# A change to a kernel

A Trainium2 kernel in Tile. Each change is traced through the code before it is run; then its result is given, and at the end why.

## The inputs

From the reference program:

~~~python
D_MODEL = 1024
BATCH = 1
SEQ = 512
DEPTH = 2
GRID_W = 64
CTX_LEN = 256
HEAD_DIM = 64
MIX_GROUP_WIDTH = D_MODEL // 2
ROPE_THETA = 10000.0
BLOCK_Q = 128
NORM_EPS = 1e-6
NEG_INF = -1e30
MLP_HIDDEN = 4 * D_MODEL
A_HEADS = MIX_GROUP_WIDTH // HEAD_DIM
A_KV_HEADS = A_HEADS // 4
B_HEADS = MIX_GROUP_WIDTH // HEAD_DIM
B_WIDTH = B_HEADS * HEAD_DIM
B_DECAY_LORA = 64
B_AAA_LORA = 64
B_GATE_LORA = 128
B_GN_EPS = 64e-5
B_IN = 3 * B_WIDTH + 2 * B_DECAY_LORA + 2 * B_AAA_LORA + B_GATE_LORA
C_HEADS = MIX_GROUP_WIDTH // HEAD_DIM
C_KV_HEADS = C_HEADS // 4
WINDOW = 128
D_HEAD_DIM = 64
D_HEADS = MIX_GROUP_WIDTH // D_HEAD_DIM
D_INNER = D_HEADS * D_HEAD_DIM
D_GROUPS = 2
D_STATE = 128
D_CONV = 5
D_XBC = D_INNER + 2 * D_GROUPS * D_STATE
CHUNK = 128
N_EVEN = (DEPTH + 1) // 2
N_ODD = DEPTH // 2
AB_SIZES = (A_HEADS * HEAD_DIM, A_KV_HEADS * HEAD_DIM, A_KV_HEADS * HEAD_DIM, B_IN)
AB_IN = sum(AB_SIZES)
CD_IN = sum(CD_SIZES)
F32 = jnp.float32
~~~

The reference program's inputs, by name, type and shape:

~~~text
x: float32 [1, 512, 1024]
c: float32 [1, 1024]
ctx: float32 [1, 256, 1024]
c_ctx: float32 [1024]
w_mod: float32 [2, 1024, 6144]
b_mod: float32 [2, 6144]
norm_mix: float32 [2, 1024]
norm_mlp: float32 [2, 1024]
w_out: float32 [2, 1024, 1024]
mlp_w1: float32 [2, 1024, 4096]
mlp_w2: float32 [2, 4096, 1024]
final_norm: float32 [1024]
ab_w_in: float32 [1, 1024, 2688]
a_q_norm: float32 [1, 64]
a_k_norm: float32 [1, 64]
b_mu_prev: float32 [1, 1920]
b_mu_next: float32 [1, 1920]
b_w0: float32 [1, 2, 512]
b_w2: float32 [1, 2, 64, 512]
b_a0: float32 [1, 2, 512]
b_a2: float32 [1, 2, 64, 512]
b_g2: float32 [1, 128, 512]
b_k_k: float32 [1, 512]
b_k_a: float32 [1, 512]
b_r_k: float32 [1, 8, 64]
b_ln_w: float32 [1, 512]
b_ln_b: float32 [1, 512]
cd_w_in: float32 [1, 1024, 2320]
c_sink: float32 [1, 8]
d_conv_w: float32 [1, 5, 1024]
d_conv_b: float32 [1, 1024]
d_dt_bias: float32 [1, 2, 8]
d_A_log: float32 [1, 2, 8]
d_D: float32 [1, 8]
d_norm_w: float32 [1, 512]
~~~

## The kernel

This version passes the check below. Parts that the changes do not touch are left out, as marked.

~~~python
import math
from contextlib import ExitStack
import numpy as np
import concourse.bass as bass
import concourse.tile as tile
from concourse import mybir
from concourse._compat import with_exitstack
F32 = mybir.dt.float32
F32R = mybir.dt.float32r
AF = mybir.ActivationFunctionType
ALU = mybir.AluOpType
AX = mybir.AxisListType
PSUM = bass.MemoryType.PSUM
DRAM = bass.MemoryType.DRAM
P = 128
D = 1024
KT = 8
NCTX = 256
NLAT = 512
NT = NCTX + NLAT
NTT = NT // P
# ... lines 22 to 25 left out
C = 32
NCH = NT // C
NB = NT // 64
WINDOW = 128
CTX_SEG = (0, NCTX, 1)
LAT_SEG = (NCTX, NLAT, 0)
HALVES = (slice(0, 64), slice(64, 128))
# ... lines 33 to 39 left out
class Cols:
    def __init__(self):
        self.at, self.parts, self.n = {}, [], 0
# ... lines 43 to 45 left out
        self.at[name] = (self.n, a.shape[1])
# ... lines 47 to 49 left out
        return np.ascontiguousarray(np.concatenate(self.parts, axis=1))
# ... lines 51 to 60 left out
    same = (p[:, None] // 64 == p[None, :] // 64).astype(f)
# ... lines 62 to 76 left out
    head, slot = p // 64, (p // 32) % 2
# ... lines 78 to 96 left out
def parameters(i):
# ... lines 98 to 103 left out
    c.add("kn", np.concatenate([i["a_k_norm"][0]] * 2))
    c.add("mup", feat(i["b_mu_prev"][0]))
    c.add("mun", feat(i["b_mu_next"][0]))
    c.add("w0", feat(i["b_w0"][0]))
    c.add("a0", feat(i["b_a0"][0]))
    c.add("kkw", feat(i["b_k_k"][0]))
    c.add("ka", feat(i["b_k_a"][0]))
    c.add("rk", feat(i["b_r_k"][0].reshape(-1)))
    c.add("lnw", feat(i["b_ln_w"][0]))
    c.add("lnb", feat(i["b_ln_b"][0]))
# ... lines 114 to 118 left out
    def rows(a):
        return np.broadcast_to(np.asarray(a).reshape(1, -1), (P, np.asarray(a).size))
    c.add("sink", rows(i["c_sink"][0]))
    c.add("dtb", rows(i["d_dt_bias"][0]))
    c.add("alog", rows(i["d_A_log"][0]))
    c.add("dskip", rows(i["d_D"][0]))
    return c
QPERM = np.concatenate([np.concatenate([np.arange(64) + 64 * h, np.arange(64) + 64 * (h + 4)]) for h in range(4)])
YPERM = np.arange(512).reshape(2, 2, 2, 64).transpose(0, 2, 1, 3).reshape(-1)
# ... lines 128 to 130 left out
def pack(i):
    i = {k: np.asarray(v) for k, v in i.items()}
# ... lines 133 to 137 left out
    o["lora"] = np.stack([i["b_w2"][0].reshape(P, 512), i["b_a2"][0].reshape(P, 512), i["b_g2"][0]])
# ... lines 139 to 146 left out
    o["win0"] = tiles_k(w[:, np.concatenate(cols)])
# ... lines 148 to 151 left out
    o["windt"] = np.ascontiguousarray(w[:, 2304:].reshape(KT, P, 16).transpose(1, 0, 2).reshape(P, KT * 16))
    rows = [np.concatenate([QPERM, 512 + n]) for n in (YPERM, np.arange(512))]
    o["wout"] = np.stack([tiles_k(i["w_out"][l][rows[l]]) for l in range(2)])
    o["w1"] = np.stack([tiles_k(i["mlp_w1"][l]) for l in range(2)])
# ... lines 156 to 162 stand in the diff
    V, A, G, T = nc.vector, nc.scalar, nc.gpsimd, nc.tensor
    def pool(name, bufs=1, space=bass.MemoryType.SB, stack=ctx, side="left"):
        waits = "pool" if space == DRAM else "tile"
        return stack.enter_context(tc.tile_pool(name=name, bufs=bufs, space=space, side=side, reuse_waits=waits))
    uid = [0]
    def u(s):
        uid[0] += 1
        return f"{s}_{uid[0]}"
# ... lines 171 to 177 left out
    def K(name, a=0, n=None):
        s, w = cc.at[name]
        return cst[:, s + a:s + (w if n is None else a + n)]
    def Q(name, a=0, n=None):
        s, w = pc.at[name]
        return par[:, s + a:s + (w if n is None else a + n)]
    ident, ones = K("ident"), K("ones")
    banks = {}
    def psum_pool(stack, side="left", **tags):
        for tag, v in tags.items():
            banks[tag] = v if isinstance(v, str) else (pool(u(f"ps_{tag}"), 1, PSUM, stack, side),) + v + (tag,)
    def psum(tag, name):
        if isinstance(banks[tag], str):
            tag = banks[tag]
        v = banks[tag]
        if isinstance(v, list):
            v.append(v.pop(0))
            v = v[0]
        p, bufs, n, tag = v
        return p.tile([P, 512 * n], F32, tag=tag, name=u(name), bufs=bufs)
    def split(hi, lo, src, lo_eng=None):
        A.activation(out=hi, in_=src, func=AF.Copy)
        (lo_eng or V).tensor_tensor(out=lo, in0=src, in1=hi.bitcast(F32), op=ALU.subtract)
    def weight(src, n=1024, pool=None):
        raw = wp.tile([P, 1024], F32, tag="wraw", name=u("wraw"), bufs=3)[:, 0:n]
        nc.sync.dma_start(raw, src)
        hi = (pool or wp).tile([P, 1024], F32R, tag="whi", name=u("whi"), bufs=3 if pool else 2)[:, 0:n]
# ... lines 205 to 212 stand in the diff
            for j, k in enumerate(ks):
                for ps, (wh, wl), w0 in items:
# ... lines 215 to 221 stand in the diff
        V.tensor_scalar(out=out, in0=tmp, scalar1=1.0, scalar2=0.5, op0=ALU.add, op1=ALU.mult)
    mhalf = cp.tile([P, 48], F32, name="mhalf")
    V.memset(mhalf, -0.5)
    def rsqrt(out, in_, scale, eps, n):
        V.tensor_scalar(out=out, in0=in_, scalar1=scale, scalar2=eps, op0=ALU.mult, op1=ALU.add)
        G.tensor_tensor(out=out, in0=out, in1=mhalf[:, 0:n], op=ALU.pow)
    modp = pool("mod")
    modT = modp.tile([P, 2, 48, 2], F32, name="modT")
    cs = modp.tile([P, KT, 32], F32, name="cs")
    V.memset(cs, 0.0)
    csg = modp.tile([P, KT * 2], F32, name="csg")
# ... lines 233 to 240 stand in the diff
                    wm = wp.tile([P, 1024], F32, tag="wraw", name=u("wmod"), bufs=3)
                    nc.sync.dma_start(wm, t["wmod"][3 * l + j - 1, k, n])
                for m in range(2):
                    r, c = 64 * n + 32 * m, slice(512 * m, 512 * m + 512)
                    if small is not None:
                        half = small.tile([P, 512], F32, tag="wm", name=u("wmod"), bufs=2)
                        nc.sync.dma_start(half, t["wmod"][3 * l + j - 1, k, n][:, c])
                    T.matmul(ps[r:r + 32, :], lhsT=cs[:, k, :], rhs=wm[:, c] if small is None else half,
                             start=k == 0, stop=k == KT - 1, tile_position=(0, r))
            yield
        if small is None:
            rows = wp.tile([P, 1024], F32, tag="wraw", name=u("mrows"), bufs=3)[:, 0:512]
# ... lines 253 to 259 stand in the diff
            out=modT[:, l, 16 * j:16 * j + 16, :].rearrange("p (n b) v -> p n b v", b=4),
            in0=pt.rearrange("p (b n r) -> p n b r", b=4, n=4)[:, :, :, 0:2],
            in1=Q("bmod", 48 * l + 16 * j, 16).rearrange("p (n b) -> p n b", b=4).unsqueeze(3).to_broadcast([P, 4, 4, 2]),
            op=ALU.add)
    def first_modulation(q, np_):
        ps = psum("mod", "mod")
        for kp in range(KT // 2):
            wm = np_.tile([P, 1024], F32, tag="wm", name=u("wmod"), bufs=6)
            nc.sync.dma_start(wm, t["wmod0"][q, kp])
            for j in range(2):
                k = 2 * kp + j
                for r in range(4):
                    T.matmul(ps[32 * r:32 * r + 32, 0:P], lhsT=cs[:, k, :], rhs=wm[:, 512 * j + P * r:512 * j + P * r + P],
                             start=k == 0, stop=k == KT - 1, tile_position=(0, 32 * r))
        rows = np_.tile([P, P], F32, tag="mrows", name=u("mrows"), bufs=2)
        V.tensor_copy(out=rows, in_=ps[:, 0:P])
        pt = psum("s", "modt")
        T.transpose(pt[:, 0:P], rows, ident)
        ks = slice(2 * q, 2 * q + 2)
        V.tensor_tensor(out=modT[:, 0, 0:16, :].rearrange("p (s k) v -> p s k v", s=2)[:, :, ks],
                        in0=pt[:, 0:P].rearrange("p (s k r) -> p s k r", s=2, k=2)[:, :, :, 0:2],
                        in1=Q("bmod", 0, 16).rearrange("p (s k) -> p s k", s=2)[:, :, ks].unsqueeze(3).to_broadcast([P, 2, 2, 2]),
                        op=ALU.add)
    def steps(*gens):
        for g in gens:
            for _ in g:
                yield
    def advance(gen):
        next(gen, None)
    def norm_scale(l, which, wname, a=None, k=0, n=KT):
        if a is None:
            a = modp.tile([P, KT, 2], F32, name=u("nscale"))
        V.scalar_tensor_tensor(out=a[:, k:k + n], in0=modT[:, l, 8 * which + k:8 * which + k + n, :], scalar=1.0,
                               in1=Q(wname, 8 * l + k, n).unsqueeze(2).to_broadcast([P, n, 2]),
                               op0=ALU.add, op1=ALU.mult)
        return a
    def mod(l, which, k, v):
        return modT[:, l, 8 * which + k, v:v + 1]
    onesr = cp.tile([P, P], F32R, name="onesr")
    V.tensor_copy(out=onesr, in_=ones)
    def add_squares(np_, acc, x, k, s, eng=G):
        ts = slice(s[0], s[0] + s[1])
        if k == 0:
            A.activation(out=acc[:, ts], in_=x[:, k, ts], func=AF.Square)
            return
        sq = np_.tile([P, NT], F32, tag="nsq", name=u("nsq"), bufs=2)
        A.activation(out=sq[:, ts], in_=x[:, k, ts], func=AF.Square)
        (V if k == KT - 1 else eng).tensor_tensor(out=acc[:, ts], in0=acc[:, ts], in1=sq[:, ts], op=ALU.add)
    def rms_rows(np_, acc, s, tag):
# ... lines 309 to 317 left out
        for j in (0, 1):
            V.tensor_tensor(out=dg[:, j, 0:n, :], in0=ident.unsqueeze(1).to_broadcast([P, n, P]),
                            in1=rr[j].bitcast(F32).unsqueeze(2).to_broadcast([P, n, P]), op=ALU.mult)
        bc = psum(tag, "nbc")[:, 0:n * P]
        for j in (0, 1):
            T.matmul(bc, lhsT=onesr, rhs=dg[:, j, 0:n, :], start=j == 0, stop=j == 1)
        return bc
    def norm_tile(np_, x, bc, a, l, shift, hh, hl, s, k, eng):
        ts = slice(s[0], s[0] + s[1])
        y = np_.tile([P, NT], F32, tag="ny", name=u("ny"), bufs=2)[:, ts]
        V.scalar_tensor_tensor(out=y, in0=x[:, k, ts], scalar=a[:, k, s[2]:s[2] + 1], in1=bc, op0=ALU.mult, op1=ALU.mult)
        A.activation(out=hh[:, k, ts], in_=y, func=AF.Identity, bias=mod(l, shift, k, s[2]))
        if eng is V:
            V.scalar_tensor_tensor(out=hl[:, k, ts], in0=y, scalar=mod(l, shift, k, s[2]),
                                   in1=hh[:, k, ts].bitcast(F32), op0=ALU.add, op1=ALU.subtract)
        else:
            G.tensor_scalar(out=y, in0=y, scalar1=mod(l, shift, k, s[2]), scalar2=None, op0=ALU.add)
            G.tensor_tensor(out=hl[:, k, ts], in0=y, in1=hh[:, k, ts].bitcast(F32), op=ALU.subtract)
    def norm_mod(np_, x, acc, a, l, shift, hh, hl, s, tag):
# ... lines 337 to 343 stand in the diff
    arD = [dr.tile([NTT, P, 4, 256], F32, name=f"arD{d}") for d in (0, 1)]
    kbD = [dr.tile([NTT, P, 4, 256], F32, name=f"kbD{d}") for d in (0, 1)]
    vD = dr.tile([NT, 2, 4, 64], F32, name="vD")
    g1D = dr.tile([4, P, NT], F32, name="g1D")
    g2D = dr.tile([4, P, NT], F32, name="g2D")
    oD = dr.tile([KT, P, NT], F32, name="oD")
    ttD = dr.tile([3, P, 1024], F32, name="ttD")
    rwp = pool("rwkv", stack=s0)
# ... lines 352 to 358 stand in the diff
        muc = rwp.tile([P, 15], F32, name="muc")
        V.tensor_tensor(out=muc, in0=Q("mup"), in1=Q("mun"), op=ALU.add)
        V.tensor_scalar(out=muc, in0=muc, scalar1=-1.0, scalar2=1.0, op0=ALU.mult, op1=ALU.add)
        with ExitStack() as sx:
            xp = pool("x0", stack=sx)
            x0 = xp.tile([P, KT, NT], F32, name="x0")
            with tc.high_priority():
                for k in range(KT):
                    (nc.sync if k % 2 else nc.scalar).dma_start(x0[:, k, :], t["x"][:, k * NT:(k + 1) * NT])
                acc = xp.tile([P, NT], F32, name="acc0")
                for k in range(KT):
                    for s in SEGS:
                        add_squares(xp, acc, x0, k, s, V)
                rb = xp.tile([P, NT], F32, name="rb")
                for s, tag in zip(SEGS, ("s", "l")):
                    A.activation(out=rb[:, s[0]:s[0] + s[1]], in_=rms_rows(xp, acc, s, tag), func=AF.Copy)
            a0 = modp.tile([P, KT, 2], F32, name="nscale")
            items = []
            for q in range(4):
                with tc.high_priority():
                    first_modulation(q, xp)
                    norm_scale(0, 1, "nmix", a0, 2 * q, 2)
                    for k in (2 * q, 2 * q + 1):
# ... lines 382 to 388 stand in the diff
                    nc.sync.dma_start(cst[:, 256:cc.n], t["const"][:, 256:cc.n])
            lead = [i[0] for i in items]
        ap = pool("a", stack=sa)
        aq = pool("a_last", stack=sa)
        lor = ap.tile([P, 3, 512], F32, name="lor")
        nc.scalar.dma_start(lor, t["lora"].rearrange("a p n -> p a n"))
        LORA = {"w2": lor[:, 0], "a2": lor[:, 1], "g2": lor[:, 2]}
        scan = ap.tile([P, 256], F32, name="scan")
        G.memset(scan, 1.0)
        G.memset(scan[:, ::C], 0.0)
        wah = ap.tile([P, 2, 8], F32, name="wah")
        for n, nm in enumerate(("w0", "a0")):
            V.tensor_scalar(out=wah[:, n], in0=Q(nm), scalar1=0.5, scalar2=None, op0=ALU.mult)
# ... lines 402 to 440 stand in the diff
        with tc.high_priority():
            wd = shifted(0, "wd", 1, lead[0], True)
        with tc.high_priority():
            ad = shifted(1, "ad", 1, lead[1])
            gd = shifted(2, "gd", 1, lead[2])
        A.activation(out=wd, in_=wd, func=AF.Tanh)
# ... lines 447 to 457 stand in the diff
        def load_k(p):
            k = shifted(3 + 3 * p, "fk", 2)
            sq = temp("sq")
            A.activation(out=sq, in_=k, func=AF.Square, scale=Q("kkw", p, 1))
            kps = psum("s", "kksum")
            token_sums(kps, 0, sq)
            kr = aq.tile([P, 12], F32, tag="kr", name=u("kr"), bufs=2)
# ... lines 465 to 490 stand in the diff
            V.tensor_tensor(out=a, in0=a, in1=kk, op=ALU.mult)
            kd.append(kd_)
            for n in range(0, NT, 256):
                V.tensor_tensor_scan(sg[:, n:n + 256], scan, sg[:, n:n + 256], 0.0, ALU.mult, ALU.add)
            e = ap.tile([P, NCH, C + 1], F32, tag="e", name=u("e"), bufs=2)
            ei = ap.tile([P, NCH, C + 1], F32, tag="ei", name=u("ei"), bufs=1)
            G.memset(e[:, :, 0:1], 1.0)
            G.memset(ei[:, :, 0:1], 1.0)
            A.activation(out=e[:, :, 1:C + 1], in_=ch(sg), func=AF.Exp, scale=-DECAY)
            A.activation(out=ei[:, :, 1:C + 1], in_=ch(sg), func=AF.Exp, scale=DECAY)
            A.activation(out=DD[d][:, p, :], in_=e[:, :, C], func=AF.Copy)
            ar = ap.tile([P, NCH, 2, C], F32, tag="ar", name=u("ar"), bufs=2)
            kb = ap.tile([P, NCH, 2, C], F32, tag="kb", name=u("kb"), bufs=2)
            inc, exc = slice(1, C + 1), slice(0, C)
# ... lines 505 to 509 left out
            V.tensor_tensor(out=ar[:, :, 1, :], in0=ch(kk), in1=fa_, op=ALU.mult)
            G.tensor_tensor(out=kb[:, :, d, :], in0=ch(kd_), in1=fb_, op=ALU.mult)
            V.tensor_tensor(out=kb[:, :, 1 - d, :], in0=ch(a), in1=fb_, op=ALU.mult)
            nc.sync.dma_start(arD[d][:, :, p, :].rearrange("i q c -> q i c"),
                                ar.rearrange("q (i c) s t -> q i (c s t)", i=NTT))
            nc.sync.dma_start(kbD[d][:, :, p, :].rearrange("i q c -> q i c"),
                                kb.rearrange("q (i c) s t -> q i (c s t)", i=NTT))
            mats.append((d, ar, kb))
        def tail(p, kd):
            r, v = rs_[p], vs[p]
            V.tensor_tensor(out=kd[0], in0=kd[0], in1=kd[1], op=ALU.add)
# ... lines 521 to 541 stand in the diff
            G.memset(n, 0.0)
            G.memset(n.rearrange("p a b -> p (a b)")[:, ::33], 1.0)
            tmp = aq.tile([P, 256], F32, tag="it", name=u("it"), bufs=1)
# ... lines 545 to 584 stand in the diff
            rsqrt(rr, sums[:, 0:12], 1.0 / 64, EPS, 12)
            lat = dst[:, NCTX:NT]
            pr = psum("l", "rot")[:, 0:512]
            T.matmul(pr, lhsT=K("perm"), rhs=lat, start=True, stop=True)
            rs = temp("rs")[:, 0:NLAT]
            V.tensor_tensor(out=rs, in0=pr, in1=K("sin"), op=ALU.mult)
            V.tensor_tensor(out=lat, in0=lat, in1=K("cos"), op=ALU.mult)
# ... lines 592 to 614 stand in the diff
        for p in range(4):
            kd, mats = [], []
            body(p, 0, kd, mats)
            if p < 3:
                load_k(p + 1)
            body(p, 1, kd, mats)
# ... lines 621 to 623 left out
            tail(p, kd)
            if p < 3:
                load_v(p + 1)
            for f in fillers[p]:
                f()
        for _ in mods:
            pass
    with ExitStack() as sb:
        psum_pool(sb, sc=(1, 2), pt=(2, 1), po=(1, 1), ch=(1, 1), zy=(2, 1))
        tp = pool("attention", stack=sb, side="right")
# ... lines 634 to 637 left out
        vtok = tp.tile([P, NTT, P], F32, name="vtok")
        nc.sync.dma_start(vtok, vaD)
        for g in (0, 1):
            kraw = wp.tile([P, 1024], F32R, tag="whi", name=u("kraw"), bufs=2)[:, 0:NT].bitcast(F32)
# ... lines 642 to 651 left out
        for n in range(3):
            G.memset(kbd[n], 0.0)
            V.tensor_tensor(out=ari[n].rearrange("p a c n -> p (a c) n")[:, :, 64:128], in0=ident[:, 0:64].unsqueeze(1).to_broadcast([P, 8, 64]),
                            in1=ident[:, 64:128].unsqueeze(1).to_broadcast([P, 8, 64]), op=ALU.add)
# ... lines 656 to 669 left out
        yacc = bp.tile([P, NTT, 2, 4, 64], F32, name="yacc")
        seen = set()
        turn = [0]
        def prepare(b):
# ... lines 674 to 693 left out
            def run():
                zks = {}
                for d in (0, 1):
# ... lines 697 to 703 left out
                    for m in (0, 1):
# ... lines 705 to 709 left out
                        pv = ps.rearrange("p (n x) -> p n x", x=P)
# ... lines 711 to 779 left out
        def outputs(state, win, j, vu):
            blk, ars, zs, _ = win
# ... lines 782 to 789 left out
            for d in (0, 1):
                i, c1, c = blk[d] // 2, blk[d] % 2, 1 - j if d else j
                dst = yacc[HALVES[c], i, c1].rearrange("p a e -> p (a e)")
                src = py[HALVES[d], 0:256]
# ... lines 794 to 806 left out
        def finish(tiles, ggs):
# ... lines 808 to 810 left out
            for j, i in enumerate(tiles):
# ... lines 812 to 815 left out
                sq = bp.tile([P, 8, 64], F32, tag="ysq", name=u("ysq"), bufs=1)
# ... lines 817 to 822 left out
            for j, i in enumerate(tiles):
# ... lines 824 to 826 left out
                pt = psum("zy", "yt")
# ... lines 828 to 839 left out
        def attend(qi, keys):
            kt0, kt1 = keys
            c0, c1 = 256 + P * kt0, 256 + P * kt1
            po = psum("po", "po")
            qr = wp.tile([P, 1024], F32R, tag="whi", name=u("qr"), bufs=2).bitcast(F32).rearrange("p (g j c) -> p g j c", g=2, j=4)
            for g in (0, 1):
                for o in HALVES:
                    nc.sync.dma_start(qr[o, g], qD[0:4, HALVES[g], P * qi:P * qi + P].rearrange("j q c -> q j c"))
            qs = wp.tile([P, 1024], F32R, tag="wlo", name=u("qs"), bufs=2).rearrange("p (g j c) -> p g j c", g=2, j=4)
            A.activation(out=qs, in_=qr, func=AF.Copy)
            V.tensor_tensor(out=qs[64:128], in0=qr[64:128], in1=qs[64:128].bitcast(F32), op=ALU.subtract)
            for g in (0, 1):
                r = HALVES[g]
                prob = []
                for j in range(4):
                    ps = psum("sc", "sc")
                    for s in SEGS:
                        if s[0] >= P * kt1:
                            continue
                        for m, kx in enumerate((kh, kl)):
                            T.matmul(ps[:, cols2(s)], lhsT=qs[:, g, j, :], rhs=kx[:, g, s[0]:s[0] + s[1]], start=m == 0, stop=m == 1)
                    st = tp.tile([P, 4], F32, tag="st", name=u("st"), bufs=6)
                    V.tensor_reduce(out=st[:, 0:1], in_=ps[:, c0:c1], op=ALU.max, axis=AX.X)
                    sc = sq8[:, qi, 2 * j + g:2 * j + g + 1]
                    V.tensor_scalar(out=st[:, 1:2], in0=st[:, 0:1], scalar1=sc, scalar2=-1.0, op0=ALU.mult, op1=ALU.mult)
                    pr = tp.tile([P, NT], F32, tag="prob", name=u("prob"), bufs=5)
                    pv = pr[:, 0:c1 - c0]
                    A.activation(out=pv, in_=ps[:, c0:c1], func=AF.Exp, scale=sc, bias=st[:, 1:2], accum_out=st[:, 2:3])
                    V.reciprocal(out=st[:, 3:4], in_=st[:, 2:3])
                    V.tensor_scalar(out=pv, in0=pv, scalar1=st[:, 3:4], scalar2=None, op0=ALU.mult)
                    prob.append(pr)
                    yield
                for kt in range(kt0, kt1):
                    pt = psum("pt", "pt")
                    for j in range(4):
                        T.transpose(pt[:, P * j:P * j + P], prob[j][:, P * (kt - kt0):P * (kt - kt0) + P], ident)
                    pts = tp.tile([P, 512], F32, tag="pts", name=u("pts"), bufs=2)
                    if kt % 2:
                        V.tensor_copy(out=pts, in_=pt)
                    else:
                        A.activation(out=pts, in_=pt, func=AF.Copy)
                    T.matmul(po[r, :], lhsT=vtok[:, kt, r], rhs=pts, start=kt == kt0, stop=kt == kt1 - 1, tile_position=(0, 64 * g))
                    yield
            o = tp.tile([P, 4, P], F32, tag="oa", name=u("oa"), bufs=1)
            A.activation(out=o.rearrange("p a c -> p (a c)"), in_=po, func=AF.Copy)
            nc.scalar.dma_start(oD[0:4, :, P * qi:P * qi + P].rearrange("a q c -> q a c"), o)
        def state_mixing(fill):
            state = None
            done = iter(())
            win, todo = prepare(0)
            for _ in todo:
                pass
            for b in range(NB):
                cur = win
# ... lines 894 to 896 left out
                if b < NB - 1:
                    win, todo = prepare(b + 1)
                for j in (0, 1):
                    with tc.high_priority():
                        vu, new = step(state, 2 * b + j, cur, j)
                    advance(fill)
                    outputs(state, cur, j, vu)
                    advance(fill)
                    state = new
                    for _ in range(3):
                        advance(todo)
                        advance(fill)
                    advance(done)
                if tiles:
# ... lines 911 to 917 stand in the diff
        for _ in attention:
            pass
    s0.close()
    xlp = pool("xlat", side="right")
    xl = xlp.tile([P, KT, NLAT], F32, name="xl")
    xc = xlp.tile([P, KT, NCTX], F32, name="xc")
# ... lines 924 to 927 left out
    class Stream:
        def __getitem__(self, ix):
            p, k, ts = ix
            if ts.start < NCTX:
                assert ts.stop <= NCTX
                return xc[p, k, ts]
            return xl[p, k, slice(ts.start - NCTX, ts.stop - NCTX)]
    x = Stream()
    class Latent:
        def __init__(self, t):
            self.t = t
        def __getitem__(self, ix):
            p, k, ts = ix
            return self.t[p, k, slice(ts.start - NCTX, ts.stop - NCTX)]
    def update(l, which, x, ps, m, segs):
        for s in segs:
            xs = x[:, m, s[0]:s[0] + s[1]]
            V.scalar_tensor_tensor(out=xs, in0=ps[:, cols2(s)], scalar=mod(l, which, m, s[2]), in1=xs, op0=ALU.mult, op1=ALU.add)
    def output_projection(l, x, half, pair, segs, then=None):
        for m in range(KT):
            w = weight(t["wout"][l, m][:, 512 * half:512 * half + 512], 512)
# ... lines 949 to 953 left out
    def load_o(mp, pair, half, segs):
        for s in segs:
            ts = slice(s[0], s[0] + s[1])
            for k in range(4):
                o = mp.tile([P, NT], F32, tag="relu", name=u("oload"), bufs=2)[:, 0:s[1]]
                nc.sync.dma_start(o, oD[4 * half + k][:, ts])
                split(pair[0][:, k, ts], pair[1][:, k, ts], o)
    def mlp(mp, md, l, x, segs, hh, hl, parts, square, then, side=iter(())):
        t0, t1 = segs[0][0], segs[-1][0] + segs[-1][1]
        ts = slice(t0, t1)
        for g in range(MLPG):
            dh, dl = dpair(md, g)
            for js in ((0, 1), (2,), (3,)) if g == 0 else ((0,), (1,), (2,), (3,)):
                items = []
                for j in js:
                    items.append((psum("w", "m1"), weight(t["w1"][l, 4 * g + j]), 0))
                    advance(side)
                product(items, hh, hl, range(KT), [(s,) for s in parts] if len(js) > 1 else (segs,))
                for j, it in zip(js, items):
                    r = mp.tile([P, NT], F32, tag="relu", name=u("relu"), bufs=2)
                    A.activation(out=r[:, ts], in_=it[0][:, 256 + t0:256 + t1], func=AF.Relu)
                    A.activation(out=r[:, ts], in_=r[:, ts], func=AF.Square)
                    split(dh[:, j, ts], dl[:, j, ts], r[:, ts])
            last = g == MLPG - 1
            for part in [(s,) for s in parts] if last else (segs,):
# ... lines 979 to 992 left out
    with ExitStack() as sc:
        psum_pool(sc, w=(3, 2), s=(1, 1), mod=(1, 1))
# ... lines 995 to 1002 left out
        scale = norm_scale(0, 4, "nmlp")
# ... lines 1004 to 1010 left out
        mods = steps(*(modulation(1, j) for j in range(3)))
# ... lines 1012 to 1025 left out
    with ExitStack() as sh:
        psum_pool(sh, w=(2, 2), l="pt", s="pt")
        sp = pool("l1", stack=sh)
        def temp(name):
            return sp.tile([P, NT], F32, tag="temp", name=u(name), bufs=3)
        def project(segs, *ns):
            items = [(psum("w", "win"), weight(t["win1"][n]), 0) for n in ns]
# ... lines 1033 to 1035 left out
        V.tensor_scalar(out=cw[:, 0:40], in0=Q("convw"), scalar1=0.5, scalar2=None, op0=ALU.mult)
        V.tensor_scalar(out=cw[:, 40:48], in0=Q("convb"), scalar1=0.5, scalar2=None, op0=ALU.mult)
        def conv(n, segs, dst):
# ... lines 1039 to 1049 left out
            sg = temp("sig")
            A.activation(out=sg[:, t0:t1], in_=f[:, t0:t1], func=AF.Tanh)
            V.scalar_tensor_tensor(out=dst, in0=sg[:, t0:t1], scalar=1.0, in1=f[:, t0:t1], op0=ALU.add, op1=ALU.mult)
        def to_tokens(src, dst, tag="l"):
# ... lines 1054 to 1063 left out
        def rotary1(dst, ps):
            raw = temp("rraw")
# ... lines 1066 to 1072 left out
        pk, pv = project(SEGS, 8, 9)
        kf1 = temp("kf1")
        A.activation(out=kf1[:, 0:NCTX], in_=pk[:, 256:512], func=AF.Copy)
# ... lines 1076 to 1082 left out
        A.activation(out=vr, in_=pv[:, 256:1024], func=AF.Copy)
# ... lines 1084 to 1096 left out
        ps = psum("w", "dt")
# ... lines 1098 to 1103 left out
        V.tensor_copy(out=dr_[0:16], in_=ps[0:16, 256:1024])
        pt = psum("s", "dtT")
# ... lines 1106 to 1108 left out
        def small(name):
# ... lines 1110 to 1113 left out
        V.tensor_tensor(out=dt, in0=pt[:, 0:96].rearrange("p (i c) -> p i c", c=16), in1=rows6("dtb"), op=ALU.add)
        A.activation(out=w1, in_=dt, func=AF.Abs)
        A.activation(out=w1, in_=w1, func=AF.Exp, scale=-1.0)
        V.tensor_scalar(out=w2_, in0=w1, scalar1=2.0, scalar2=None, op0=ALU.add)
        V.reciprocal(out=w2_, in_=w2_)
        V.tensor_tensor(out=w1, in0=w1, in1=w2_, op=ALU.mult)
        V.tensor_tensor(out=w2_, in0=w1, in1=w1, op=ALU.mult)
        V.tensor_scalar(out=w3, in0=w2_, scalar1=2.0 / 17, scalar2=None, op0=ALU.mult)
        for n in (15, 13, 11, 9, 7, 5, 3):
            V.scalar_tensor_tensor(out=w3, in0=w3, scalar=2.0 / n, in1=w2_, op0=ALU.add, op1=ALU.mult)
        V.scalar_tensor_tensor(out=w3, in0=w3, scalar=2.0, in1=w1, op0=ALU.add, op1=ALU.mult)
        V.scalar_tensor_tensor(out=dt, in0=dt, scalar=0.0, in1=w3, op0=ALU.max, op1=ALU.add)
        am = sp.tile([P, 16], F32, name="am")
        A.activation(out=am, in_=Q("alog"), func=AF.Exp)
        V.tensor_scalar(out=am, in0=am, scalar1=-1.0, scalar2=None, op0=ALU.mult)
        V.tensor_tensor(out=dta, in0=dt, in1=am.unsqueeze(1).to_broadcast(N6), op=ALU.mult)
        pt = psum("s", "acs")
# ... lines 1131 to 1137 left out
        V.tensor_scalar(out=nacs, in0=acs, scalar1=-1.0, scalar2=None, op0=ALU.mult)
        A.activation(out=eacs, in_=acs, func=AF.Exp)
        A.activation(out=cdec, in_=sums[:, 2], func=AF.Exp)
        V.tensor_tensor(out=wst, in0=sums[:, 2], in1=acs, op=ALU.subtract)
        A.activation(out=wst, in_=wst, func=AF.Exp)
        V.tensor_tensor(out=wst, in0=wst, in1=dt, op=ALU.mult)
        def attend1(qi):
# ... lines 1145 to 1147 left out
            po = psum("po", "po")
            for g in (0, 1):
                r = slice(64 * g, 64 * g + 64)
                prob = []
                for j in range(4):
# ... lines 1153 to 1168 left out
                    pv = pr[:, 0:256 + P * n]
# ... lines 1170 to 1176 left out
                for m, kt in enumerate(kts):
                    pt = psum("pt", "pt")
# ... lines 1179 to 1188 left out
            pv = po.rearrange("p (a c) -> p a c", c=P)
            A.activation(out=oh, in_=pv, func=AF.Copy)
            V.tensor_tensor(out=ol, in0=pv, in1=oh.bitcast(F32), op=ALU.subtract)
        attention = steps(*(attend1(qi) for qi in range(2, NTT)))
# ... lines 1193 to 1196 left out
        def project_z(half):
            ps = psum("w", "z")
            for n in (0, 1):
                wh, wl = weight(t["winz"][half, n])
                for i in range(4):
                    ts = slice(NCTX + P * i, NCTX + P * i + P)
# ... lines 1203 to 1228 left out
    with ExitStack() as si:
        hps.close()
        psum_pool(si, yd=(1, 1), ss=(2, 1), pt2=(1, 1))
# ... lines 1232 to 1259 left out
        def own(i):
            ts = slice(P * (i - 2), P * (i - 2) + P)
# ... lines 1262 to 1295 left out
        def rest(i):
            ts = slice(P * (i - 2), P * (i - 2) + P)
            y = ys[i]
            for d in (0, 1):
                po = psum("ss", "yo")
# ... lines 1301 to 1308 left out
            for g in (0, 1):
                sq = sp.tile([P, 256], F32, tag="gsq", name=u("gsq"), bufs=1)
# ... lines 1311 to 1315 left out
            pt = psum("ss", "yT")
# ... lines 1317 to 1329 left out
        todo, before = states(), iter(())
# ... lines 1331 to 1338 left out
        for _ in before:
            go(1)
        for _ in attention:
            pass
    with ExitStack() as so:
        psum_pool(so, w2=(1, 2))
# ... lines 1345 to 1347 left out
    with ExitStack() as se:
        psum_pool(se, s=(1, 1), mod=(1, 1), w=(3, 2))
# ... lines 1350 to 1355 left out
        scale = norm_scale(1, 4, "nmlp")
# ... lines 1357 to 1360 left out
        def to_out(s):
            ts = slice(s[0] - NCTX, s[0] - NCTX + s[1])
            bc = rms_rows(mp, acc, s, "s" if s[0] == NCTX else "mod")
# ... lines 1364 to 1384 left out
~~~

## The check

Each version is built for the chip and then run in the instruction-level simulator with its race detector on. The run must end, and the outputs must be finite and agree with the reference within bounds. A version can fail by a data race, a semaphore race, a deadlock, NaN or inf, wrong values, a read of memory that it has not written, or a refusal by the build. The simulator fills memory that was never written with NaN and refuses most reads of bytes that still belong to an earlier tile. Tile gives a tile its slot at its first write; tiles of one tag take their slots in the order in which the code first writes them, while other ready work may be reordered; a deadlock over slots is found when the kernel is built.

## Change 1, to the kernel above

~~~diff
--- before.py
+++ after.py
@@ -156,7 +156,11 @@
     w2 = i["mlp_w2"].reshape(2, MLPG, 4, P, 4, 2, P)
     o["w2"] = np.ascontiguousarray(w2.transpose(0, 1, 4, 3, 5, 2, 6).reshape(2, MLPG, 4, P, 1024))
     return o
-MODS = [0]*3+[1]*20
+INVS = 'GVV'
+FILL = '[[],[q_[3]],[q_[2]],[aqk,avv,q_[0],q_[1]]]'
+AMODS = [1,2]
+BMODS = []
+MODS = [0]*6+[1]*4+[2]*11
 @with_exitstack
 def tile_trunk(ctx: ExitStack, tc: tile.TileContext, t: dict, out, cc: Cols, pc: Cols):
     nc = tc.nc
@@ -205,8 +209,18 @@
         lo = (pool or wp).tile([P, 1024], F32R, tag="wlo", name=u("wlo"), bufs=3 if pool else 2)[:, 0:n]
         split(hi, lo, raw)
         return hi, lo
+    SEGS = (CTX_SEG, LAT_SEG)
     def cols2(seg):
         return slice(256 + seg[0], 256 + seg[0] + seg[1])
+    class Split:
+        def __init__(self, tag, name):
+            self.parts = {s[0]: psum(tag, name)[:, 0:s[1]] for s in SEGS}
+        def __call__(self, s):
+            return self.parts[s[0]]
+    def part(ps, s):
+        return ps(s) if isinstance(ps, Split) else ps[:, cols2(s)]
+    def tokens(s):
+        return slice(s[0], s[0] + s[1])
     def product(items, xh, xl, ks, segs, first=True, last=True, k0=0):
         n = len(ks)
         for sg in segs:
@@ -215,7 +229,7 @@
                     c = slice(w0 + 128 * (k0 + j), w0 + 128 * (k0 + j + 1))
                     for q, (a, b) in enumerate(((wh, xh), (wh, xl), (wl, xh))):
                         for s in sg:
-                            T.matmul(ps[:, cols2(s)], lhsT=a[:, c], rhs=b[:, k, s[0]:s[0] + s[1]],
+                            T.matmul(part(ps, s), lhsT=a[:, c], rhs=b[:, k, s[0]:s[0] + s[1]],
                                      start=first and j == 0 and q == 0, stop=last and j == n - 1 and q == 2)
     def sigmoid(out, in_, tmp, halfbias=None):
         A.activation(out=tmp, in_=in_, func=AF.Tanh, scale=0.5, **({} if halfbias is None else {"bias": halfbias}))
@@ -233,8 +247,8 @@
     sigmoid(csg, Q("cv"), csg)
     V.tensor_tensor(out=cs[:, :, 0:2], in0=Q("cv").rearrange("p (k v) -> p k v", v=2),
                     in1=csg.rearrange("p (k v) -> p k v", v=2), op=ALU.mult)
-    def modulation(l, j, small=None):
-        ps = psum("mod", "mod")
+    def modulation(l, j, small=None, tags=("mod", "s")):
+        ps = psum(tags[0], "mod")
         for k in range(KT):
             for n in range(2):
                 if small is None:
@@ -253,7 +267,7 @@
         else:
             rows = small.tile([P, 512], F32, tag="wm", name=u("mrows"), bufs=2)
         V.tensor_copy(out=rows, in_=ps)
-        pt = psum("s", "modt")
+        pt = psum(tags[1], "modt")
         for b in range(4):
             T.transpose(pt[:, 128 * b:128 * b + 128], rows[:, 128 * b:128 * b + 128], ident)
         V.tensor_tensor(
@@ -337,7 +351,6 @@
         bc = rms_rows(np_, acc, s, tag)
         for k in range(KT):
             norm_tile(np_, x, bc, a, l, shift, hh, hl, s, k, G if s[2] else V)
-    SEGS = (CTX_SEG, LAT_SEG)
     s0 = ctx.enter_context(ExitStack())
     qD = dr.tile([5, P, NT], F32, name="qD")
     vaD = dr.tile([P, NTT, P], F32, name="vaD")
@@ -352,7 +365,7 @@
     DD = [rwp.tile([P, 4, NCH], F32, name=f"DD{d}") for d in (0, 1)]
     sq8 = rwp.tile([P, NTT, 8], F32, name="sq8")
     with ExitStack() as sa:
-        psum_pool(sa, w=(2, 2), l=(1, 2), s=(1, 1), mod=(1, 1))
+        psum_pool(sa, w=(3, 1), l=(3, 1), s=(1, 1), mod=(1, 1))
         hp_ = pool("h", stack=sa, side="right")
         hh = hp_.tile([P, KT, NT], F32R, name="hh")
         hl = hp_.tile([P, KT, NT], F32R, name="hl")
@@ -382,7 +395,7 @@
                         for s in SEGS:
                             norm_tile(xp, x0, rb[:, s[0]:s[0] + s[1]], a0, 0, 0, hh, hl, s, k, V)
                 if q == 0:
-                    items = [(psum("l" if n == 2 else "w", "win"), weight(t["win0"][n], pool=xp), 0) for n in range(3)]
+                    items = [(Split("l" if n == 2 else "w", "win"), weight(t["win0"][n], pool=xp), 0) for n in range(3)]
                 for it in [items] if q < 3 else [[i] for i in items]:
                     product(it, hh, hl, range(2 * q, 2 * q + 2), [(s,) for s in SEGS], q == 0, q == 3, 2 * q)
                 if q == 2:
@@ -402,39 +415,40 @@
         kac = ap.tile([P, 4], F32, name="kac")
         V.tensor_scalar(out=kac, in0=Q("ka"), scalar1=-1.0, scalar2=1.0, op0=ALU.mult, op1=ALU.add)
         def project(*ns):
-            items = [(psum("w", "win"), weight(t["win0"][n]), 0) for n in ns]
+            items = [(Split("w", "win"), weight(t["win0"][n]), 0) for n in ns]
             product(items, hh, hl, range(KT), (SEGS,) if len(ns) == 1 else [(s,) for s in SEGS])
             for _ in ns:
-                for _ in range(MODS[n]):
+                for _ in range(MODS[ns[0]]):
                     advance(mods)
             return items[0][0] if len(ns) == 1 else [i[0] for i in items]
-        mods = steps(modulation(0, 1), modulation(0, 2))
+        mods = steps(*(modulation(0, j) for j in AMODS))
         def shifted(n, name, bufs=2, ps=None, copy=False):
             if ps is None:
                 ps = project(n)
-            src = ps[:, 256:1024]
-            if copy:
-                src = temp("raw")
-                A.activation(out=src, in_=ps[:, 256:1024], func=AF.Copy)
             i = F_INDEX[F_ORDER[n]]
             f = ap.tile([P, NT], F32, tag=name, name=u(name), bufs=bufs)
-            A.activation(out=f, in_=src, func=AF.Identity, scale=muc[:, i:i + 1])
             for s in SEGS:
-                a, b = s[0], s[0] + s[1]
-                V.scalar_tensor_tensor(out=f[:, a + 1:b], in0=src[:, a:b - 1], scalar=Q("mup", i, 1), in1=f[:, a + 1:b],
-                                       op0=ALU.mult, op1=ALU.add)
-                V.scalar_tensor_tensor(out=f[:, a:b - 1], in0=src[:, a + 1:b], scalar=Q("mun", i, 1), in1=f[:, a:b - 1],
-                                       op0=ALU.mult, op1=ALU.add)
+                ts, src = tokens(s), ps(s)
+                if copy:
+                    src = temp("raw")[:, ts]
+                    A.activation(out=src, in_=ps(s), func=AF.Copy)
+                y = f[:, ts]
+                A.activation(out=y, in_=src, func=AF.Identity, scale=muc[:, i:i + 1])
+                for o, r, m in ((slice(1, s[1]), slice(0, s[1] - 1), "mup"), (slice(0, s[1] - 1), slice(1, s[1]), "mun")):
+                    V.scalar_tensor_tensor(out=y[:, o], in0=src[:, r], scalar=Q(m, i, 1), in1=y[:, o], op0=ALU.mult, op1=ALU.add)
             return f
+        def tile_of(ps, i):
+            s = SEGS[i >= NCTX // P]
+            return ps(s)[:, P * i - s[0]:P * i - s[0] + P]
         def token_sums(ps, c, sq):
             for i in range(NTT):
                 T.matmul(ps[:, c + 2 * i:c + 2 * i + 2], lhsT=sq[:, P * i:P * i + P], rhs=K("blk2"), start=True, stop=True)
         def token_broadcast(r, name):
             e = temp("tbc").rearrange("p (i h e) -> p i h e", i=NTT, h=2)
             V.tensor_copy(out=e, in_=r.rearrange("p (i h) -> p i h", h=2).unsqueeze(3).to_broadcast([P, NTT, 2, 64]))
-            ps = psum("l", name)
+            ps = Split("l", name)
             for i in range(NTT):
-                T.matmul(ps[:, 256 + P * i:256 + P * i + P], lhsT=e[:, i, :, :].rearrange("p h e -> p (h e)"), rhs=ident, start=True, stop=True)
+                T.matmul(tile_of(ps, i), lhsT=e[:, i, :, :].rearrange("p h e -> p (h e)"), rhs=ident, start=True, stop=True)
             return ps
         def temp(name):
             return aq.tile([P, NT], F32, tag="temp", name=u(name), bufs=3)
@@ -447,11 +461,11 @@
         sigmoid(gd, gd, gd)
         abm = [None] * 3
         def lora(wname, d, p, src):
-            ps = psum("w" if p == 3 and wname == "w2" else "l", "lora")
+            ps = Split("l", "lora")
             r = slice(64 * d, 64 * d + 64)
             for s in SEGS:
-                T.matmul(ps[:, cols2(s)], lhsT=LORA[wname][r, P * p:P * p + P], rhs=src[r, s[0]:s[0] + s[1]], start=True, stop=True)
-            return ps[:, 256:1024]
+                T.matmul(ps(s), lhsT=LORA[wname][r, P * p:P * p + P], rhs=src[r, s[0]:s[0] + s[1]], start=True, stop=True)
+            return ps
         def ch(x):
             return x.rearrange("p (c t) -> p c t", t=C)
         ks, kks, rs_, vs = {}, {}, {}, {}
@@ -465,26 +479,34 @@
             rsqrt(kr, kps[:, 0:12], 1.0, 1e-12, 12)
             kk = ap.tile([P, NT], F32, tag="kk", name=u("kk"), bufs=2)
             bc = token_broadcast(kr, "kkbc")
-            V.scalar_tensor_tensor(out=kk, in0=k, scalar=Q("kkw", p, 1), in1=bc[:, 256:1024], op0=ALU.mult, op1=ALU.mult)
+            for s in SEGS:
+                ts = tokens(s)
+                V.scalar_tensor_tensor(out=kk[:, ts], in0=k[:, ts], scalar=Q("kkw", p, 1), in1=bc(s), op0=ALU.mult, op1=ALU.mult)
             ks[p], kks[p] = k, kk
         def load_r(p):
             rs_[p] = shifted(4 + 3 * p, "fr", 2)
         def load_v(p):
             v = vs[p] = shifted(5 + 3 * p, "fv", 2)
             vt = temp("vt").rearrange("p (i c) -> p i c", c=P)
-            pv = psum("l", "vt")
+            pv = Split("l", "vt")
             for i in range(NTT):
-                T.transpose(pv[:, 256 + P * i:256 + P * i + P], v[:, P * i:P * i + P], ident)
-            A.activation(out=vt.rearrange("p i c -> p (i c)"), in_=pv[:, 256:1024], func=AF.Copy)
+                T.transpose(tile_of(pv, i), v[:, P * i:P * i + P], ident)
+            for s in SEGS:
+                A.activation(out=vt.rearrange("p i c -> p (i c)")[:, tokens(s)], in_=pv(s), func=AF.Copy)
             for h in (0, 1):
                 nc.sync.dma_start(vD[:, h, p, :].rearrange("(i q) e -> q i e", q=P), vt[:, :, 64 * h:64 * h + 64])
         def body(p, d, kd, mats):
             k, kk, r = ks[p], kks[p], rs_[p]
             sg = ap.tile([P, NT], F32, tag="sg", name=u("sg"), bufs=2)
-            A.activation(out=sg, in_=lora("w2", d, p, wd), func=AF.Tanh, scale=0.5, bias=wah[:, 0, 4 * d + p:4 * d + p + 1])
+            ps = lora("w2", d, p, wd)
+            for s in SEGS:
+                A.activation(out=sg[:, tokens(s)], in_=ps(s), func=AF.Tanh, scale=0.5, bias=wah[:, 0, 4 * d + p:4 * d + p + 1])
             A.activation(out=sg, in_=sg, func=AF.Copy, scale=0.5, bias=0.5)
             a = ap.tile([P, NT], F32, tag="aa", name=u("aa"), bufs=2)
-            sigmoid(a, lora("a2", d, p, ad), a, wah[:, 1, 4 * d + p:4 * d + p + 1])
+            ps = lora("a2", d, p, ad)
+            for s in SEGS:
+                A.activation(out=a[:, tokens(s)], in_=ps(s), func=AF.Tanh, scale=0.5, bias=wah[:, 1, 4 * d + p:4 * d + p + 1])
+            V.tensor_scalar(out=a, in0=a, scalar1=1.0, scalar2=0.5, op0=ALU.add, op1=ALU.mult)
             kd_ = ap.tile([P, NT], F32, tag="kd", name=u("kd"), bufs=2)
             G.tensor_scalar(out=kd_, in0=a, scalar1=Q("ka", p, 1), scalar2=kac[:, p:p + 1], op0=ALU.mult, op1=ALU.add)
             G.tensor_tensor(out=kd_, in0=kd_, in1=k, op=ALU.mult)
@@ -521,21 +543,24 @@
             V.tensor_tensor(out=kd[0], in0=kd[0], in1=r, op=ALU.mult)
             rkb = ap.tile([P, P], F32, tag="rkb", name=u("rkb"), bufs=1)
             V.tensor_scalar(out=rkb, in0=K("blk"), scalar1=Q("rk", p, 1), scalar2=None, op0=ALU.mult)
-            pb = psum("l", "bonus")
+            pb = Split("l", "bonus")
             for s in SEGS:
-                T.matmul(pb[:, cols2(s)], lhsT=rkb, rhs=kd[0][:, s[0]:s[0] + s[1]], start=True, stop=True)
-            g2 = temp("g2")
-            V.tensor_tensor(out=g2, in0=v, in1=pb[:, 256:1024], op=ALU.mult)
-            pg = psum("l", "gate")
+                T.matmul(pb(s), lhsT=rkb, rhs=kd[0][:, tokens(s)], start=True, stop=True)
+            g1, g2 = temp("g1"), temp("g2")
             for s in SEGS:
-                T.matmul(pg[:, cols2(s)], lhsT=LORA["g2"][:, P * p:P * p + P], rhs=gd[:, s[0]:s[0] + s[1]], start=True, stop=True)
-            V.scalar_tensor_tensor(out=g2, in0=g2, scalar=Q("lnb", p, 1), in1=pg[:, 256:1024], op0=ALU.add, op1=ALU.mult)
-            g1 = temp("g1")
-            A.activation(out=g1, in_=pg[:, 256:1024], func=AF.Copy, scale=Q("lnw", p, 1))
+                V.tensor_tensor(out=g2[:, tokens(s)], in0=v[:, tokens(s)], in1=pb(s), op=ALU.mult)
+            pg = Split("l", "gate")
+            for s in SEGS:
+                T.matmul(pg(s), lhsT=LORA["g2"][:, P * p:P * p + P], rhs=gd[:, tokens(s)], start=True, stop=True)
+            for s in SEGS:
+                y = g2[:, tokens(s)]
+                V.scalar_tensor_tensor(out=y, in0=y, scalar=Q("lnb", p, 1), in1=pg(s), op0=ALU.add, op1=ALU.mult)
+                A.activation(out=g1[:, tokens(s)], in_=pg(s), func=AF.Copy, scale=Q("lnw", p, 1))
             for dst, g in ((g1D, g1), (g2D, g2)):
                 for h in (0, 1):
                     nc.sync.dma_start(dst[2 * (p // 2) + h, HALVES[p % 2]], g[HALVES[h]])
-        def inverse(g):
+        INV = [eval(q) for q in INVS]
+        def inverse(g, eng):
             m = aq.tile([P, 32, 32], F32, tag="im", name=u("im"), bufs=1)
             V.transpose(m.rearrange("p a b -> p (a b)"), abm[g])
             n = abm[g]
@@ -545,40 +570,44 @@
             for s in range(31):
                 rows, w = 31 - s, s + 1
                 tm = tmp[:, 0:rows * w].rearrange("p (a b) -> p a b", b=w)
-                V.tensor_tensor(out=tm, in0=m[:, s + 1:32, s:s + 1].to_broadcast([P, rows, w]),
+                eng.tensor_tensor(out=tm, in0=m[:, s + 1:32, s:s + 1].to_broadcast([P, rows, w]),
                                 in1=n[:, s:s + 1, 0:w].to_broadcast([P, rows, w]), op=ALU.mult)
-                V.tensor_tensor(out=n[:, s + 1:32, 0:w], in0=n[:, s + 1:32, 0:w], in1=tm, op=ALU.subtract)
+                eng.tensor_tensor(out=n[:, s + 1:32, 0:w], in0=n[:, s + 1:32, 0:w], in1=tm, op=ALU.subtract)
             V.transpose(m[0:64].rearrange("p a b -> p (a b)"), n[0:64].rearrange("p a b -> p (a b)"))
             V.transpose(m[64:128].rearrange("p a b -> p (a b)"), n[64:128].rearrange("p a b -> p b a"))
             nc.sync.dma_start(ttD[g], m.rearrange("p a b -> p (a b)"))
         def triangles(p, mats):
-            ps = psum("l", "ab")
-            psv = ps[:, 256:1024].rearrange("q (c y) -> q c y", y=C)
+            ps = Split("l", "ab")
+            psv = [ps(s).rearrange("q (c y) -> q c y", y=C) for s in SEGS]
+            n0 = NCTX // C
             for d, ar, kb in mats:
                 for c in range(NCH):
                     for h in (0, 1):
                         rows = slice(64 * h, 64 * h + 64)
                         q = 2 * d + h
                         l, r = (kb[rows, c, 1, :], ar[rows, c, 1, :]) if d == 0 else (ar[rows, c, 1, :], kb[rows, c, 0, :])
-                        T.matmul(psv[32 * q:32 * q + 32, c, :], lhsT=l, rhs=r, start=True, stop=True, tile_position=(64 * h, 32 * q))
+                        T.matmul(psv[c >= n0][32 * q:32 * q + 32, c - (n0 if c >= n0 else 0), :], lhsT=l, rhs=r,
+                                 start=True, stop=True, tile_position=(64 * h, 32 * q))
             c0 = 0
             while c0 < NCH:
                 g, at = divmod(NCH * p + c0, 32)
-                n = min(32 - at, NCH - c0)
+                n = min(32 - at, (n0 if c0 < n0 else NCH) - c0)
                 if at == 0:
                     abm[g] = aq.tile([P, 32, 32], F32, tag="abm", name=u("abm"), bufs=2)
-                V.tensor_tensor(out=abm[g][:, :, at:at + n], in0=psv[:, c0:c0 + n, :].rearrange("q c y -> q y c"),
+                b = c0 - (n0 if c0 >= n0 else 0)
+                V.tensor_tensor(out=abm[g][:, :, at:at + n], in0=psv[c0 >= n0][:, b:b + n, :].rearrange("q c y -> q y c"),
                                 in1=K("abmask").unsqueeze(2).to_broadcast([P, 32, n]), op=ALU.mult)
                 c0 += n
             for g in range(NCH * p // 32, NCH * (p + 1) // 32):
                 with tc.high_priority(-400 if g < 2 else None):
-                    inverse(g)
+                    inverse(g, INV[g])
         def attention_qk(n, nm, j):
             ps = project(n)
             dst = aq.tile([P, NT], F32, tag="qf", name=u("qf"), bufs=1)
-            A.activation(out=dst, in_=ps[:, 256:1024], func=AF.Copy, scale=Q(nm))
             sq = temp("sq")
-            A.activation(out=sq, in_=ps[:, 256:1024], func=AF.Square)
+            for s in SEGS:
+                A.activation(out=dst[:, tokens(s)], in_=ps(s), func=AF.Copy, scale=Q(nm))
+                A.activation(out=sq[:, tokens(s)], in_=ps(s), func=AF.Square)
             sums = psum("s", "qksum")
             token_sums(sums, 0, sq)
             rr = aq.tile([P, 12], F32, tag="kr", name=u("rr"), bufs=2)
@@ -592,23 +621,28 @@
             V.tensor_tensor(out=lat, in0=lat, in1=rs, op=ALU.add)
             if j is None:
                 bc = token_broadcast(rr, "kbc")
-                V.tensor_tensor(out=dst, in0=dst, in1=bc[:, 256:1024], op=ALU.mult)
+                for s in SEGS:
+                    V.tensor_tensor(out=dst[:, tokens(s)], in0=dst[:, tokens(s)], in1=bc(s), op=ALU.mult)
             else:
                 V.tensor_scalar(out=sq8[:, :, 2 * j:2 * j + 2], in0=rr.rearrange("p (i h) -> p i h", h=2), scalar1=0.125, scalar2=None, op0=ALU.mult)
             nc.scalar.dma_start(qD[4 if j is None else j], dst)
         def attention_v():
             ps = project(16)
             vraw = temp("vraw")
-            A.activation(out=vraw, in_=ps[:, 256:1024], func=AF.Copy)
-            pv = psum("l", "vtok")
+            for s in SEGS:
+                A.activation(out=vraw[:, tokens(s)], in_=ps(s), func=AF.Copy)
+            pv = Split("l", "vtok")
             for i in range(NTT):
-                T.transpose(pv[:, 256 + P * i:256 + P * i + P], vraw[:, P * i:P * i + P], ident)
+                T.transpose(tile_of(pv, i), vraw[:, P * i:P * i + P], ident)
             vt = temp("vtok")
-            A.activation(out=vt, in_=pv[:, 256:1024], func=AF.Copy)
+            for s in SEGS:
+                A.activation(out=vt[:, tokens(s)], in_=pv(s), func=AF.Copy)
             nc.scalar.dma_start(vaD.rearrange("p i c -> p (i c)"), vt)
         def attention_q(j):
             return lambda: attention_qk(17 + j, "qn", j)
-        fillers = [[], [attention_q(3)], [attention_q(2)], [lambda: attention_qk(15, "kn", None), attention_v, attention_q(0), attention_q(1)]]
+        aqk, avv = lambda: attention_qk(15, "kn", None), attention_v
+        q_ = [attention_q(j) for j in range(4)]
+        fillers = eval(FILL)
         load_k(0)
         load_r(0)
         load_v(0)
@@ -911,7 +945,10 @@
                     done = steps(done, finish(tiles, ggs))
             for _ in done:
                 pass
-        attention = steps(*(attend(qi, (0, 2) if qi < 2 else (0, NTT)) for qi in range(NTT)))
+        fill = [attend(qi, (0, 2) if qi < 2 else (0, NTT)) for qi in range(NTT)]
+        for at, j in BMODS:
+            fill.insert(at, modulation(0, j, tags=("po", "pt")))
+        attention = steps(*fill)
         for _ in range(40):
             advance(attention)
         state_mixing(attention)
~~~

### Trace

1. The hunks in order.
- Constants: `INVS`, `FILL`, `AMODS`, `BMODS`; `MODS` becomes 21 entries.
- `SEGS` moves up; `Split` takes two PSUM tiles of one tag (widths 256 and 512); `part`, `tokens` added.
- `product` writes `part(ps, s)`.
- `modulation` takes tags, defaults "mod" and "s".
- Old `SEGS` line removed.
- Phase-A PSUM: w=(3,1), l=(3,1), s, mod.
- Lead `items` become `Split` ("w", "w", "l").
- `project`, `shifted`, `token_broadcast` work per segment; `temp("raw")` moves inside the segment loop; `tile_of` added.
- `lora` always uses "l".
- `load_k`, `load_v`, `body`, `tail`, `attention_qk`, `attention_v`: per-segment reads.
- `inverse` takes `eng`; g=0 runs on GpSimd.
- `triangles` splits chunks at `n0`.
- `fillers` via `eval`; `fill` list for attention.

2. PSUM space. The tuple order follows `p, bufs, n, tag = v` and `p.tile([P, 512 * n], F32, ... bufs=bufs)`. Before: w 2×2 + l 1×2 + s 1 + mod 1 = 8 banks. After: w 3×1 + l 3×1 + 1 + 1 = 8 banks. The Trainium skill, "PSUM — Partial Sum Buffer", gives 8 banks of 512 fp32 per partition, so the total fits exactly. Each part is [P,512], one bank, sliced to 256 or 512 columns, so every matmul output stays inside its bank.

3. Lead items: how many "w" tiles are live together? At q == 0 the line `items = [(Split("l" if n == 2 else "w", "win"), ...) for n in range(3)]` creates:
- n=0: w tiles W0c, W0l
- n=1: w tiles W1c, W1l
- n=2: l tiles L2c, L2l

Tag "w" has 3 slots for four tiles. In the passing version it held two tiles of two banks each with bufs=2, exactly enough.

4. First-write order. For q=0 the call is `product(items, hh, hl, range(0, 2), [(s,) for s in SEGS], True, False, 0)`. The loops are `for sg in segs`, then `for j, k in enumerate(ks)`, then `for ps, (wh, wl), w0 in items`.
- sg = CTX, j=0, k=0: W0c first written (slot 1), W1c (slot 2), L2c.
- sg = CTX, j=1: accumulation into the same three.
- sg = LAT, j=0: W0l first written (slot 3), then W1l needs a fourth slot.

All three slots are taken, so W1l's first matmul waits for one of W0c, W1c, W0l to be released.

5. When can one be released? A tile is released after all its accesses. W0c is written again at q=1, 2 and 3: `for it in [items] if q < 3 else [[i] for i in items]: product(it, ..., q == 0, q == 3, 2 * q)`, with `stop` only at q=3. It is then read in `wd = shifted(0, "wd", 1, lead[0], True)` through `A.activation(out=src, in_=ps(s), func=AF.Copy)`. W0l has the same life. W1c is read in `shifted(1, "ad", 1, lead[1])`. So every holder needs its matmuls of q=1..3, which the code places after W1l's first write on TensorE.

6. Can reordering escape? Suppose TensorE could postpone the whole W1l chain, finish W0c over k=0..7, let `shifted` evacuate it, then start W1l. That evacuation writes `temp("raw")` from pool `aq` and `f` from pool `ap`. Both pools open at `ap = pool("a", stack=sa)` and `aq = pool("a_last", stack=sa)`, after the `with ExitStack() as sx:` block has closed pool `xp`. The weights of the lead items come from `weight(t["win0"][n], pool=xp)`, and W1l's matmuls read `wh`, `wl` of item 1 in `xp`. All three pools are on the left side, so `ap` and `aq` start where `xp` lay. `xp` holds x0 at 8×768×4 = 24576 B, `whi` and `wlo` at 3×4096 B each, `wm` at 6×4096 B, and more. `ap` holds `lor` (6144 B), wd/ad/gd, and fk, kk, fr, fv, sg, aa, kd, e, ar, kb at two buffers of about 3 to 6 KiB each; together with `aq` this covers the region of `xp`. The pools use `reuse_waits="tile"`, so whether the particular tiles "raw" and "wd" land on item 1's weight bytes is not shown by the printed lines. If "raw" does, the chain closes: W1l waits for W0c's release, which waits for the write of raw, which waits for item 1's weights, which wait for W1l's matmuls.

7. Whether Tile moves the remaining work of one of W0c, W0l and W1c, plus its readers, ahead of W1l is the open question. Tiles of one tag keep their first-write order, which W0c, W1c, W0l, W1l satisfies either way; other ready work may move. For W0c the escape therefore exists only if step 6's overlap does not bind. Four simultaneously open accumulations on three slots is the fault the lines show.

8. "l" tag after the lead. L2c and L2l hold two of three slots until `gd = shifted(2, ...)`. Tag "l" is also used by `rms_rows(xp, acc, s, "l")`, a [P,512] tile sliced to `n * P` = 512 columns, which fits and is released by the copy into `rb`. In `tail`, pb (2 tiles) is read into g2 before pg's second tile needs a slot, so the rotation closes.

9. `triangles`. `n0` = 256/32 = 8. psv[0] is [P,8,32], psv[1] is [P,16,32]. c=7 maps to psv[0] index 7, c=8 to psv[1] index 0, c=23 to index 15. For p=0: c0=0, n=8; c0=8, at=8, n=16. For p=1: g=0, at=24, n=8; then g=1, at=0, n=16. For p=3: 72 → g=2, at=8, n=8; at=16, n=16. All in range. Row tiles h=0 and h=1 still write different quadrants q.

10. `inverse` on GpSimd for g=0. Operands m, n, tmp are SBUF fp32, legal for GpSimd; each op stays on its own partitions. `eval('G')` in a comprehension may not see the local `G` on older Python versions, and `eval(FILL)` reads names of the same frame; a failure there would stop the build.

11. `MODS[ns[0]]`: projections 6..9 give 4 advances, 10..20 give 22; the two generators yield 16 times, so `for _ in mods: pass` finds nothing left. `temp` in `tail`: g2 is first written before g1, as before. `shifted` with copy uses two raw tiles of three slots. `tile_of`: i=1 gives CTX columns 128..256, i=5 gives LAT 384..512. `BMODS` is empty.

12. Weighing. Banks, indices and operands close in steps 2 and 8 to 11. The first fault met is in the lead projection: four "w" tiles accumulate across q=0..3 on three slots, and W1l's slot depends on readers that sit behind pool `xp` closing. The forecast is a slot deadlock found at build; a pass would require the scheduler to defer W1l past the evacuation of one of W0c, W0l and W1c, and an `eval` scope error is the lesser alternative.

Verdict before the run: it deadlocks (chance of passing: 25 in 100).

### Result

The version deadlocked.

~~~text
DeadlockException: Deadlock detected!
Tile win_48_285 (needed by I-321, InstMatmult from kernel.py::232) is waiting for a slot of tag 'w' of pool 'ps_w_1' (bufs=3); all of that tag's slots are held by win_42_276, win_43_277, win_47_284.
Tile whi_117_834 (needed by I-836, InstActivation from kernel.py::203) is waiting for a slot of tag 'whi' of pool 'weights' (bufs=2); all of that tag's slots are held by whi_111_771, whi_98_683.
Tile wmod_169_1236 (needed by I-1237, InstDMACopy from kernel.py::256) is waiting for a slot of tag 'wraw' of pool 'weights' (bufs=3); all of that tag's slots are held by wraw_116_832, wraw_136_946, wraw_166_1182.
If the tiles on a line above must be live at the same time, raise bufs= for their tag or give some of them another tag.
  line 1417, in kernel: with tile.TileContext(nc, schedule_with_timeline_sim=True) as tc:
~~~

## Trying a fix

Steps 3 to 5 found it: win_48 is item 1's latent part, and win_42, win_43 (item 0) and win_47 (item 1's context part) hold all three "w" slots, open until q == 3. A repair must keep six parts open: three on "w", three on "l".

~~~diff
--- before.py
+++ after.py
@@ -215,5 +215,5 @@
     class Split:
         def __init__(self, tag, name):
-            self.parts = {s[0]: psum(tag, name)[:, 0:s[1]] for s in SEGS}
+            self.parts = {s[0]: psum(g, name)[:, 0:s[1]] for s, g in zip(SEGS, tag * 2)}
         def __call__(self, s):
             return self.parts[s[0]]
@@ -396,5 +396,5 @@
                             norm_tile(xp, x0, rb[:, s[0]:s[0] + s[1]], a0, 0, 0, hh, hl, s, k, V)
                 if q == 0:
-                    items = [(Split("l" if n == 2 else "w", "win"), weight(t["win0"][n], pool=xp), 0) for n in range(3)]
+                    items = [(Split(("w", "wl", "l")[n], "win"), weight(t["win0"][n], pool=xp), 0) for n in range(3)]
                 for it in [items] if q < 3 else [[i] for i in items]:
                     product(it, hh, hl, range(2 * q, 2 * q + 2), [(s,) for s in SEGS], q == 0, q == 3, 2 * q)
~~~

The lead now opens three "w" and three "l" tiles, exactly the slots there are, and PSUM stays at 8 banks. One-letter tags double to the same tag for both parts, while "wl" gives context "w" and latent "l". The "l" tile of rms_rows is copied into rb first, and later "l" users come after the readers of lead[1] and lead[2]. The risk is a later fault hidden so far, in the two-part rotation on three slots or in the GpSimd inverse; neither shows in the printed lines. Chance of passing: 82 in 100.

The patched version passed the check.

The run confirms that three "w" and three "l" accumulators let the build order the lead projection and that the outputs agree; it was not run on a chip. The fault is cured with no part of the change lost; the lead now fills all of "l" as well, so the next "l" tile waits until a lead part on "l" has been read. The try's "must keep six parts open" was too strict: a lead projected one item at a time would hold fewer parts. `project(*ns)` with two numbers would use four "w" tiles, but it finishes both context parts before it first writes the latent ones; the printed calls pass one.

## Why change 1 failed

Tiles of one tag that must be live together have to fit its `bufs`; the code and the message give this rule. A slot is freed only after the tile's last access, so a bank total that fits does not help. Before the change `w=(2, 2)` gave two slots of two banks, and each lead item on "w" took one slot for both segments. The message does not print the edge that kept Tile from deferring the waiting matmul.

On a chip. The build stops while the instructions are being ordered, so no program exists and nothing reaches a chip.

The trace in hindsight. Steps 3 to 5 decided it, and they hold. Step 6 rested on a guess about pool addresses and `reuse_waits="tile"`; the message neither confirms nor refutes it. Step 7's open question is settled in outcome: Tile did not defer the fourth tile, though the blocking edge is not named. Step 10's `eval` doubt is settled: the build reached scheduling, and the patched version passed. Steps 8, 9 and 11 found no fault, and the patched version showed none there.

To carry over. When one PSUM tile is split into several tiles of the same tag, count the tiles whose accumulations are open together, from first write to last access, against that tag's `bufs`; a bank total that fits does not show this.
